# A change to a kernel

A Trainium2 kernel in Tile. Each change is traced through the code before it is run; then its result is given, and at the end why.

## The inputs

From the reference program:

~~~python
D_MODEL = 1024
BATCH = 1
SEQ = 256
DEPTH = 2
DEC_BATCH = 1
DEC_SEQ = 1024
PAST_LEN = 128
N_MIXERS = 2
N_GLA = (DEPTH + 1) // 2
N_SG = DEPTH // 2
GLA_HEADS = 4
GLA_DK = D_MODEL // 2
GLA_DV = D_MODEL
GLA_HK = GLA_DK // GLA_HEADS
GLA_HV = GLA_DV // GLA_HEADS
GLA_RANK = 16
GLA_TAU = 16.0
GLA_CHUNK = 64
SG_CHUNK = 128
SG_GROUPS = 4
SG_WIDTH = D_MODEL
SG_GD = SG_WIDTH // SG_GROUPS
FFN_HIDDEN = -(-8 * D_MODEL // 768) * 256
EPS = 1e-6
kernel_name = 'hybrid_gla_sgu_adaln_encoder'
_first_inputs = setup_inputs
_narrow_inputs = setup_inputs
~~~

The reference program's inputs, by name, type and shape:

~~~text
x_prompt: float32 [1, 256, 1024]
x_sample: float32 [1, 1024, 1024]
c_prompt: float32 [1, 1024]
c_sample: float32 [1, 1024]
norm_g: float32 [2, 4, 1024]
w_ada: float32 [2, 1024, 6144]
b_ada: float32 [2, 6144]
gla_w_in: float32 [1, 1024, 3072]
gla_w_gk1: float32 [1, 2, 1024, 16]
gla_w_gk2: float32 [1, 2, 16, 512]
gla_b_gk: float32 [1, 2, 512]
gla_g_head: float32 [1, 256]
gla_w_out: float32 [1, 1024, 1024]
sg_w_in: float32 [1, 1024, 2048]
sg_b_in: float32 [1, 2048]
sg_ln_g: float32 [1, 1024]
sg_ln_b: float32 [1, 1024]
sg_w_s: float32 [1, 4, 128, 128]
sg_b_s: float32 [1, 4, 128]
sg_w_out: float32 [1, 1024, 1024]
ffn_w_in: float32 [2, 1024, 5632]
ffn_w_out: float32 [2, 2816, 1024]
~~~

## The kernel

This version passes the check below. Parts that the changes do not touch are left out, as marked.

~~~python
from contextlib import ExitStack
import concourse.bass as bass
import concourse.tile as tile
from concourse import mybir
from concourse._compat import with_exitstack
from concourse.masks import make_identity
F32 = mybir.dt.float32
F32R = mybir.dt.float32r
U32 = mybir.dt.uint32
AF = mybir.ActivationFunctionType
ALU = mybir.AluOpType
PSUM = bass.MemoryType.PSUM
DRAM = bass.MemoryType.DRAM
D = 1024
KD = 8
NP = 256
NS = 1024
HID = 2816
NH = HID // 128
HEADS = 4
EPS = 1e-6
GELU_A = 0.7978845608028654
GELU_B = 0.044715 * GELU_A
BLK = {"A": 512, "B": 512, "C": 256}
COND = {"A": 0, "B": 0, "C": 1}
ORDER = ["C", "A", "B"]
DRING = 5
# ... lines 28 to 33 stand in the diff
    tc: tile.TileContext,
    x_prompt, x_sample, c_prompt, c_sample, norm_g, w_ada, b_ada,
    gla_w_in, gla_w_gk1, gla_w_gk2, gla_b_gk, gla_g_head, gla_w_out,
    sg_w_in, sg_b_in, sg_ln_g, sg_ln_b, sg_w_s, sg_b_s, sg_w_out,
    ffn_w_in, ffn_w_out, y_prompt, y_sample,
):
    nc = tc.nc
    pe, act, dve, pool, dma = nc.tensor, nc.scalar, nc.vector, nc.gpsimd, nc.sync.dma_start
    const = ctx.enter_context(tc.tile_pool(name="const", bufs=1))
    hp = ctx.enter_context(tc.tile_pool(name="hp", bufs=1))
    rawp = ctx.enter_context(tc.tile_pool(name="rawp", bufs=3))
    up = ctx.enter_context(tc.tile_pool(name="up", bufs=DRING))
    psp = ctx.enter_context(tc.tile_pool(name="psp", bufs=1, space=PSUM))
    drp = ctx.enter_context(tc.tile_pool(name="drp", bufs=1, space=DRAM))
    uid = [0]
    def nm(s):
        uid[0] += 1
        return f"{s}_{uid[0]}"
    def ps_mm(wide=True):
        ps_mm.i += 1
        if wide and ps_mm.i % 5 >= 2:
            return ps_so()
        return psp.tile([128, 512], F32, tag="mm", bufs=2, name=nm("pmm"))
    ps_mm.i = 0
    def ps_ax():
        return psp.tile([128, 512], F32, tag="ax", bufs=3, name=nm("pax"))
    def ps_so():
        return psp.tile([128, 512], F32, tag="so", bufs=3, name=nm("pso"))
# ... lines 62 to 64 left out
    pool.memset(ones_d, 1.0 / D)
# ... lines 66 to 68 left out
    vec2 = const.tile([128, 96], F32)
    mods = [const.tile([128, 6, 2, 8], F32, name=nm("mods")) for _ in range(2)]
    sct = const.tile([128, 2, 8], F32)
    V_NG, V_GK, V_SGB, V_GH, V_C = 0, 64, 72, 80, 82
    hhi = {b: hp.tile([128, KD, n], F32R, name=nm("hhi" + b)) for b, n in BLK.items()}
    hlo = {b: hp.tile([128, KD, n], F32R, name=nm("hlo" + b)) for b, n in BLK.items()}
# ... lines 75 to 81 stand in the diff
            self.ready = []
            self.pos = 0
            self.n = 0
            self.spare = None
            self.pair = None
        def raw(self, src, shape):
            raw = rawp.tile([128, 1024], F32, tag="raw", name=nm("raw"))
            if shape is None:
                dma(out=raw, in_=src)
            else:
# ... lines 92 to 98 stand in the diff
                hi, lo = both[:, 0, :], both[:, 1, :]
# ... lines 100 to 111 stand in the diff
            elif key[0] == "us":
                w = self.sums()
# ... lines 114 to 132 stand in the diff
        def next(self, key, ahead=2):
            self.ahead(1)
            k, hi, lo = self.ready.pop(0)
            assert k == key, (k, key)
            self.ahead(ahead)
            return hi, lo
    units = Units()
    class Work:
        def __init__(self):
            self.q = []
            self.credit = 0.0
        def push(self, gen):
            self.q.append(gen)
            return gen
        def tick(self, us):
            self.credit += us
            while self.q and self.credit > 0:
                try:
                    self.credit -= next(self.q[0])
                except StopIteration:
                    self.q.pop(0)
            if not self.q:
                self.credit = 0.0
        def drain(self, gen=None):
            while self.q and (gen is None or gen in self.q):
                g = self.q.pop(0)
                for _ in g:
                    pass
                if g is gen:
                    break
            self.credit = 0.0
    vec = Work()
    fill = Work()
    def drain_with(gen, other):
        while gen in vec.q:
            vec.tick(1.0)
            if other is not None:
                next(other, None)
    def tick(us, rate=0.7):
        vec.tick(us * rate)
        fill.tick(us)
    def cols(w, m, width=128, k0=0, kn=KD):
        v = w.rearrange("(k p) m -> p k m", p=128)
        return v[:, k0 : k0 + kn, m : m + width]
    def spec_cols(key, w, c0):
        units.specs.append((key, cols(w, c0), 128))
    def spec_half(key, w, c0, i):
        units.specs.append((key, cols(w, c0, 256, 4 * i, 4), 256))
# ... lines 181 to 183 left out
        spec_cols(("k", h), W_in, 512 + h * 128)
        for i in range(2):
            spec_half(("v", h, i), W_in, 1024 + h * 256, i)
        for i in range(2):
            spec_cols(("r", h, i), W_in, 2048 + h * 256 + i * 128)
    def spec_out(tag, w):
# ... lines 190 to 196 stand in the diff
            spec_cols(("a", L, j), wi, j * 128)
            spec_cols(("b", L, j), wi, HID + j * 128)
        for j in range(NPL, NH):
# ... lines 200 to 211 stand in the diff
    for hf in range(2):
        for i in range(4):
            units.specs.append((("sv", hf, i), cols(sg_w_in[0], 1024 + hf * 512, 512, 2 * i, 2), 512))
    for m in range(1, 8):
        spec_cols(("su", m), sg_w_in[0], m * 128)
    spec_out("so", sg_w_out[0])
    spec_ffn(1)
    def mm3(ps, w, blk, ks=range(KD)):
        hi, lo = w
        for k in ks:
            c = slice(k * 128, (k + 1) * 128)
            pe.matmul(ps, lhsT=hi[:, c], rhs=hhi[blk][:, k, :], start=(k == 0), stop=False)
            pe.matmul(ps, lhsT=hi[:, c], rhs=hlo[blk][:, k, :], start=False, stop=False)
            pe.matmul(ps, lhsT=lo[:, c], rhs=hhi[blk][:, k, :], start=False, stop=(k == KD - 1))
    def mm3_tok(ps, w2, blk, t0):
        i = 0
        for k in range(KD):
            whi, wlo = w2[k // 4]
            c = slice((k % 4) * 256, (k % 4 + 1) * 256)
            t = slice(t0, t0 + 128)
            for l, r in (
                (hhi[blk][:, k, t], whi[:, c]),
                (hlo[blk][:, k, t], whi[:, c]),
                (hhi[blk][:, k, t], wlo[:, c]),
            ):
                pe.matmul(ps, lhsT=l, rhs=r, start=(i == 0), stop=(i == 3 * KD - 1))
                i += 1
    def ada_group(L, g, wp, tag, nb, ahead=0, half=None):
        ps = ps_ax()
        pieces = [(k, hf) for k in range(KD) for hf in ((0,) if half is not None else (0, 1))]
        raws = []
        def load(i):
            k, hf = pieces[i]
            raw = wp.tile([128, 1024], F32, tag=tag, bufs=nb, name=nm("wada"))
            w = w_ada[L, k * 128 : (k + 1) * 128, g * 2048 : (g + 1) * 2048]
# ... lines 247 to 251 left out
        for i, (k, hf) in enumerate(pieces):
# ... lines 253 to 255 left out
            raw = raws[i]
# ... lines 257 to 299 left out
    def sq_add(acc, a, k, p):
        n = a.shape[-1]
        if k == 0:
            act.activation(acc, a, AF.Square)
        else:
            sq = p.tile([128, n], F32, tag="sq", name=nm("sq"))
            act.activation(sq, a, AF.Square)
            dve.tensor_add(acc, acc, sq)
    def rstd_of(acc, n, p, ones=ones_d, exp=False):
# ... lines 309 to 327 left out
    def apply_norm(blk, L, first, xt, r, keep=None, ks=range(KD)):
# ... lines 329 to 331 left out
        last = None
        for k in ks:
# ... lines 334 to 341 left out
            last = (k, u, sh)
# ... lines 343 to 348 left out
    def post_norm(blk, L, first, y, acc, xs, xd, p, acc2=None, pre=None):
# ... lines 350 to 352 left out
        kn = 512 // n
# ... lines 354 to 359 left out
        for k in range(KD):
            if k % kn == 0:
                xk = pre.pop(0)
# ... lines 363 to 376 left out
    def load_piece(p, src, blk, i):
        n = BLK[blk]
        kn = 512 // n
        t = p.tile([128, kn, n], F32, tag="xk", bufs=3, name=nm("xk"))
        dma(out=t, in_=src[blk][:, i * kn : (i + 1) * kn, :])
        return t
    def split_h(blk, k, a):
        act.copy(hhi[blk][:, k, :], a)
        dve.tensor_sub(hlo[blk][:, k, :], a, hhi[blk][:, k, :].bitcast(F32))
    def old_heads(blk, ld, hs=range(6)):
        kn = 512 // BLK[blk]
# ... lines 388 to 397 left out
    gl1 = tc.tile_pool(name="gl1", bufs=1, reuse_waits="tile")
# ... lines 399 to 403 left out
    def vproj(blk, wv, rate=1.0):
        nt = BLK[blk] // 128
        v = (g1p if blk != "B" else glp[0]).tile([128, nt, 256], F32, tag="v" + blk, name=nm("v"))
# ... lines 407 to 413 left out
    with tc.tile_pool(name="st", bufs=1, reuse_waits="tile") as st:
# ... lines 415 to 417 left out
        dma(out=rows1[V_C : V_C + 8, :], in_=c_sample.rearrange("a (k p) -> (a k) p", p=128))
        dma(out=rows1[V_C + 8 : V_C + 16, :], in_=c_prompt.rearrange("a (k p) -> (a k) p", p=128))
        dma(out=rows1[V_NG : V_NG + 64, :], in_=ngr)
        dma(out=rows1[V_GK : V_GK + 8, :], in_=gla_b_gk[0].rearrange("e (h p) -> (e h) p", p=128))
        dma(out=rows1[V_SGB : V_SGB + 8, :], in_=sg_b_in[0, 0:1024].rearrange("(k p) -> k p", p=128))
        dma(out=rows1[V_GH : V_GH + 2, :], in_=gla_g_head[0].rearrange("(k p) -> k p", p=128))
        dma(out=rows2, in_=b_ada.rearrange("l (k p) -> (l k) p", p=128))
# ... lines 425 to 432 left out
        src = {"A": (x_sample[0], 0), "B": (x_sample[0], 512), "C": (x_prompt[0], 0)}
# ... lines 434 to 436 left out
        def load_x(blk, tiles=None, bank=ps_mm):
# ... lines 438 to 443 left out
                a = rawp.tile([128, D], F32, tag="raw", name=nm("xtok"))
# ... lines 445 to 450 left out
                    (act.copy if hf or blk == "B" else dve.tensor_copy)(
                        t[:, 4 * hf : 4 * hf + 4, i * 128 : (i + 1) * 128], ps.rearrange("p (j t) -> p j t", j=4)
                    )
        class STP:
            def tile(self, shape, dt, tag, name):
                return st.tile(shape, dt, tag=tag, bufs=3 if tag == "r" else 2, name=name)
        stp = STP()
        accs = {}
        def norm_b():
            n = BLK["B"]
            acc = st.tile([128, n], F32, tag="accB", bufs=1, name=nm("acc"))
# ... lines 462 to 468 left out
        def squares(blk):
            accs[blk] = st.tile([128, BLK[blk]], F32, tag="acc" + blk, bufs=1, name=nm("acc"))
            for k in range(KD):
                sq_add(accs[blk], xt[blk][:, k, :], k, stp)
        class ADP:
            i = 0
            def tile(self, shape, dt, tag, bufs, name):
                self.i += 1
                return up.tile(shape, dt, tag=("uhi", "ulo")[self.i % 2], name=name)
# ... lines 478 to 485 left out
        raw = rawp.tile([128, 1024], F32, tag="raw", name=nm("raw"))
# ... lines 487 to 505 left out
        def gk1(ps, blk, ks=range(KD)):
# ... lines 507 to 511 left out
            tmp = stp.tile([128, BLK[blk]], F32, tag="sq", name=nm("g1t"))
# ... lines 513 to 522 left out
        def qk(blk, wq, wk, rate=0.7):
# ... lines 524 to 532 left out
        def products(i, blk, n=0):
# ... lines 534 to 569 left out
        vec.drain(gen_b)
        ps = ps_mm(False)
# ... lines 572 to 575 left out
    with tc.tile_pool(name="gl", bufs=1, reuse_waits="tile") as gl:
        glp[0] = gl
        NTQ = 6
# ... lines 579 to 589 left out
        raw = rawp.tile([128, 1024], F32, tag="raw", name=nm("raw"))
# ... lines 591 to 594 left out
        for e in range(2):
            hi, lo = w2[e]
# ... lines 597 to 601 left out
        def tq(n):
            return gl.tile([128, n], F32, tag="tq", bufs=NTQ, name=nm("tq"))
        def prep(h, e, blk, out):
# ... lines 605 to 613 left out
            t1, t2 = tq(n), tq(n)
# ... lines 615 to 623 left out
            if e == 0:
                dve.tensor_tensor_scan(t1, rm, t2, 0.0, ALU.mult, ALU.add)
                last = v1[:, :, 63:64]
            else:
                dve.tensor_tensor_scan(t1[:, ::-1], rm, t2[:, ::-1], 0.0, ALU.mult, ALU.add)
                last = v1[:, :, 0:1]
# ... lines 630 to 643 left out
            t3 = lambda a: a.rearrange("p (t c) -> p t c", c=128)
# ... lines 645 to 652 left out
            j0, j1 = (128, 0) if e == 0 else (0, 1)
# ... lines 654 to 661 left out
        def step(h, e, blk, pr):
# ... lines 663 to 667 left out
            tiles = list(range(nt)) if e == 0 else list(range(nt))[::-1]
# ... lines 669 to 682 left out
            for i in range(nt):
                for j in range(2):
                    c0 = i * 128 + j * 64
# ... lines 686 to 699 left out
            for j, i in enumerate(tiles):
                S = state[e]
                c0 = i * 128
                first = seq_first and j == 0
                last = seq_last and j == nt - 1
# ... lines 705 to 733 left out
            def tile(self, shape, dt, tag, name):
                return tq(shape[1])
        tqp = TQP()
        r_done = set()
        def rproj(h, pairs):
            ws = {}
            for d, blk in pairs:
# ... lines 741 to 744 left out
                hi, lo = ws[d]
# ... lines 746 to 756 left out
        def head_norm(blk):
# ... lines 758 to 760 left out
            acc = tq(n)
# ... lines 762 to 791 left out
        def old_load(blk):
            kn = 512 // BLK[blk]
# ... lines 794 to 799 left out
        RATES = (
# ... lines 801 to 803 left out
        for h in range(HEADS):
            if h > 0:
# ... lines 806 to 808 left out
                vec.drain()
# ... lines 810 to 819 left out
            vec.drain()
            fill.drain()
            pairs = [(d, b) for b in ORDER for d in range(2)] if h == 3 else [(d, b) for d in range(2) for b in ORDER]
            fill.push(rproj(h, pairs))
            for i, (e, blk) in enumerate(STEPS):
# ... lines 825 to 827 left out
                rate = RATES[h == 3][e][blk]
# ... lines 829 to 850 left out
            fill.drain()
# ... lines 852 to 856 left out
        vec.drain()
    gl1.__exit__(None, None, None)
    yp = ctx.enter_context(tc.tile_pool(name="yp", bufs=1, reuse_waits="tile"))
    bt = ctx.enter_context(tc.tile_pool(name="bt", bufs=2, reuse_waits="tile"))
    vec.push(old_heads("B", lambda k: load_piece(bt, og_dr[0], "B", k)))
    class Halves:
        def __init__(self, tiles, per):
            self.tiles, self.per = tiles, per
# ... lines 865 to 867 left out
    def ypart(blk, h, dt=F32, shape=None):
        return yp.tile(shape or [128, 4 if blk != "C" else KD, BLK[blk]], dt, tag=f"y{blk}{h}", name=nm("y"))
    def ytile(blk):
        hs = (0, 1) if blk != "C" else (0,)
        return Halves([ypart(blk, h) for h in hs], KD // len(hs))
    def acc_tile(blk):
        return bt.tile([128, BLK[blk]], F32, tag="acc" + blk, bufs=1, name=nm("acc"))
    y_of = {}
    def out_proj(tag, L, xs, xd):
        gens = {}
        for p, blks in enumerate((["C", "A"], ["B"])):
            ys = {b: ytile(b) for b in blks}
            acc = {b: acc_tile(b) for b in blks}
            if p == 0:
                order = [(m, "C") for m in range(4)] + [(m, "A") for m in range(4)]
# ... lines 883 to 886 left out
            for m, b in order:
                if m not in w:
                    w[m] = units.next((tag, p, m), 1 if p == 0 and m < 4 else 2)
                ps = ps_mm()[:, : BLK[b]]
                mm3(ps, w[m], b)
                act.copy(ys[b][:, m, :], ps)
                sq_add(acc[b], ys[b][:, m, :], m, bt)
                tick(5.2 * BLK[b] / 512, 1.0 if p else 0.9)
            if p == 0:
                vec.drain()
                fill.drain()
                units.ahead(2)
            y_of.update(ys)
            for b in blks:
                gens[b] = boundary(b, L, True, ys[b], acc[b], xs, xd)
                if p == 0:
                    vec.push(gens[b])
        return gens
    def boundary(blk, L, first, y, acc, xs, xd):
        if xd is None:
            yield from post_norm(blk, L, first, y, acc, xs, xd, bt)
            return
        acc2 = acc_tile(blk)
        yield from post_norm(blk, L, first, y, acc, xs, xd, bt, acc2)
        yield 1.5
# ... lines 912 to 920 stand in the diff
            dve.tensor_sub(lo, t[:, i, :], hi.bitcast(F32))
        def combos(ya, yb):
            a0, a1, b0, b1 = ya.tiles + yb.tiles
            sh = [col(md, 3, 0, 4 + i) for i in range(4)]
            dsh = bt.tile([128, 4], F32, tag="dsh", bufs=1, name=nm("dsh"))
            dve.tensor_sub(dsh, md[:, 3, 0, 4:8], md[:, 3, 0, 0:4])
            for i in range(4):
                dve.tensor_sub(b0[:, i, :], a0[:, i, :], b0[:, i, :])
                yield 0.7
                dve.scalar_tensor_tensor(out=a0[:, i, :], in0=a1[:, i, :], scalar=dsh[:, i : i + 1], in1=a0[:, i, :], op0=ALU.add, op1=ALU.subtract)
                yield 0.7
                dve.scalar_tensor_tensor(out=a1[:, i, :], in0=a1[:, i, :], scalar=sh[i], in1=b0[:, i, :], op0=ALU.add, op1=ALU.subtract)
                yield 0.7
                dve.scalar_tensor_tensor(out=b1[:, i, :], in0=b1[:, i, :], scalar=sh[i], in1=a1[:, i, :], op0=ALU.add, op1=ALU.subtract)
                yield 0.7
            for i in range(4):
                split_t(b0, hhi["A"][:, i, :], hlo["A"][:, i, :], i)
                yield 0.7
            T[2] = ypart("B", 0, F32R), ypart("C", 0, F32R, [128, 4, 512])
            T[3] = tuple(fp.tile([128, 4, 512], F32R, tag=f"t3{p}", name=nm("t3")) for p in "hl")
            for n, t in ((2, a1), (3, a0)):
# ... lines 942 to 951 stand in the diff
            hi, lo = w
            xh, xl = x
            for k in range(4):
                c = slice((4 * half + k) * 128, (4 * half + k + 1) * 128)
# ... lines 956 to 974 stand in the diff
            ada = None
            if L == 0 and blk == "B":
                ada = ada_group(1, 0, rawp, "raw", 3, 2)
            drain_with(gens_in[blk], ada)
            if ada is not None:
                fill.push(ada)
            if blk == "A":
                vec.push(gens_in["B"])
            if blk == "B":
                tp = vec.push(combos(*(y_of[b] for b in "AB")))
            for j in range(NPL):
# ... lines 986 to 998 stand in the diff
            a, c = ps_so(), ps_ax()
            t1 = bt.tile([128, 512], F32, tag="t", name=nm("c11"))
            u2 = bt.tile([128, 512], F32, tag="r", name=nm("u2"))
            seven(a, wa, 0, x_part("B", 0), True)
            act.copy(t1, a)
            tick(2.7, 0.7)
            seven(c, wa, 1, x_part("B", 1), True)
            dve.tensor_add(t1, t1, c)
            act.activation(t1, t1, AF.Silu)
            tick(2.7, 0.7)
            units.ahead(2)
            pc = ps_ax()[:, :256]
            mm3(pc, wa, "C")
            sc = bt.tile([128, 256], F32, tag="xk", bufs=3, name=nm("sc"))
            act.activation(sc, pc, AF.Silu)
            tick(2.9, 0.7)
            seven(a, ws, 1, T[2], False)
            act.copy(u2, a)
            tick(2.7, 0.7)
            b = psp.tile([128, 512], F32, tag="mm", bufs=2, name=nm("pmm"))
            seven(b, ws, 0, x_part("A", 0), True)
            c22 = bt.tile([128, 512], F32, tag="sq", name=nm("c22"))
            act.copy(c22, b)
# ... lines 1022 to 1116 stand in the diff
            dma(out=t, in_=src_row.partition_broadcast(128))
            return t
        bv = bc_row(sg_b_in[0, 1024:2048], 1024)
        lng = bc_row(sg_ln_g[0], 1024)
        bsb = sg.tile([128, 4, 128], F32)
        dma(out=bsb.rearrange("p g t -> p (g t)"), in_=sg_b_s[0].rearrange("g t -> (g t)").partition_broadcast(128))
# ... lines 1123 to 1125 left out
        def gelu2(x, out):
            w = x.shape[-1]
            t = bt.tile([128, w], F32, tag="sq", name=nm("ge"))
# ... lines 1129 to 1134 left out
        def sv_proj(hf, blk, wv, rate=0.8):
            nt = BLK[blk] // 128
            if blk not in vv:
                parts = ytile(blk).tiles
                vv[blk] = Halves([t.rearrange("p k n -> p (k n)").rearrange("p (t d) -> p t d", d=1024) for t in parts], 2)
            v = vv[blk]
            c = slice(hf * 512, (hf + 1) * 512)
            for i in range(nt):
                ps = ps_mm()
                t = slice(i * 128, (i + 1) * 128)
                for k in range(KD):
                    whi, wlo = wv[k // 2]
                    w = slice((k % 2) * 512, (k % 2 + 1) * 512)
                    pe.matmul(ps, lhsT=hhi[blk][:, k, t], rhs=whi[:, w], start=(k == 0), stop=False)
                    pe.matmul(ps, lhsT=hlo[blk][:, k, t], rhs=whi[:, w], start=False, stop=False)
                    pe.matmul(ps, lhsT=hhi[blk][:, k, t], rhs=wlo[:, w], start=False, stop=(k == KD - 1))
# ... lines 1151 to 1179 left out
        def ln_apply(blk, half, lnb):
            v = vv[blk]
            mv, rs = mvs[blk]
            c = slice(half * 512, (half + 1) * 512)
# ... lines 1184 to 1187 left out
        us = {}
        def u_pre(m, blk, w):
            n = BLK[blk]
            ps = ps_mm()[:, :n]
# ... lines 1192 to 1194 left out
            us[m, blk] = u
        def u_gelu(m):
            for blk in ORDER:
                gelu2(us[m, blk], us[m, blk])
                yield 1.3 * BLK[blk] / 512
        raw = rawp.tile([128, 1024], F32, tag="raw", name=nm("raw"))
        dma(out=raw[:, 0:512].rearrange("p (g s) -> p g s", g=4), in_=sg_w_s[0].rearrange("g t s -> t g s"))
        pw = ps_ax()
        for g in range(4):
            pe.transpose(pw[:, g * 128 : (g + 1) * 128], raw[:, g * 128 : (g + 1) * 128], ident)
        dve.tensor_copy(wst.rearrange("p g t -> p (g t)"), pw)
        w_u0 = units.next(("su", 0), 2)
        w0 = [units.next(("sv", 0, i), (2, 1, 1, 0)[i]) for i in range(4)]
        for blk in ORDER:
            ada = ada_group(1, 1, rawp, "raw", 3, 2) if blk == "B" else None
            drain_with(nxt[blk], ada)
# ... lines 1211 to 1218 stand in the diff
                units.ahead(1)
            sv_proj(0, blk, w0)
        for blk in ORDER:
            vec.push(gelu_v(blk, 0))
        vec.push(u_gelu(0))
        w1 = [units.next(("sv", 1, i), (2, 1, 1, 0)[i]) for i in range(4)]
        for ib, blk in enumerate(ORDER):
            sv_proj(1, blk, w1)
            vec.push(gelu_v(blk, 1))
            vec.push(ln_stats(blk))
        lnb = bc_row(sg_ln_b[0], 1024)
        for half in range(2):
            for blk in ORDER:
                vec.push(ln_apply(blk, half, lnb))
        def u_proj(m, blk, w):
            u_pre(m, blk, w)
            u = us[m, blk]
            gelu2(u, u)
            tick(5.2 * BLK[blk] / 512, 0.7)
        def spatial(m, blk, spill=True):
# ... lines 1239 to 1241 left out
            ps = ps_ax()[:, :n]
            for i in range(nt):
                pe.matmul(ps[:, i * 128 : (i + 1) * 128], lhsT=vv[blk][:, i, m * 128 : (m + 1) * 128], rhs=wst[:, g, :], start=True, stop=True)
            t = bt.tile([128, n], F32, tag="t", name=nm("sp"))
# ... lines 1246 to 1249 left out
            u = us[m, blk]
            dve.scalar_tensor_tensor(out=u, in0=u, scalar=0.5, in1=t, op0=ALU.mult, op1=ALU.mult)
            if spill:
                dma(out=og_dr[1][blk][:, m, :], in_=u)
        def reload(blk):
            n = BLK[blk]
            kn = 512 // n
            pre = [load_piece(bt, og_dr[1], blk, 0)]
            yield 0.3
            for i in range(6 // kn):
# ... lines 1260 to 1262 left out
                for j in range(kn):
                    split_h(blk, i * kn + j, a[:, j, :])
                    yield 0.6 * n / 512
        def tail(blk):
            for m in (6, 7):
                spatial(m, blk, spill=False)
                split_h(blk, m, us[m, blk])
                yield 2.0 * BLK[blk] / 512
        for m in range(1, 6):
            w = units.next(("su", m))
            if m == 1:
                for blk in ORDER:
                    u_pre(1, blk, w)
                    tick(5.2 * BLK[blk] / 512, 1.0)
                while len(vec.q) > 3:
                    vec.drain(vec.q[0])
                vec.q.insert(0, u_gelu(1))
            else:
                for blk in ORDER:
                    u_proj(m, blk, w)
            if m == 2:
                vec.drain(vec.q[0]) if len(vec.q) > 3 else None
            if m == 5:
                vec.drain()
            for blk in ORDER:
                spatial(m - 1, blk)
        for blk in ORDER:
            spatial(5, blk)
        w67 = [units.next(("su", m)) for m in (6, 7)]
        for blk in ORDER:
            for m in (6, 7):
                u_proj(m, blk, w67[m - 6])
            vec.push(reload(blk))
            vec.push(tail(blk))
        vec.drain()
# ... lines 1298 to 1307 stand in the diff
        def rows_out(blk, y):
            d, o = dst[blk]
            for i in range(BLK[blk] // 128):
                ot = rawp.tile([128, D], F32, tag="raw", name=nm("ot"))
                for hf in range(2):
                    emit(blk, y, i, ot, hf)
                    yield 0.7
                dma(out=d[o + i * 128 : o + (i + 1) * 128, :], in_=ot)
        def rows_c():
            ts = []
            for hf in range(2):
                t = rawp.tile([128, 4, 256], F32, tag="raw", name=nm("xc"))
# ... lines 1320 to 1326 stand in the diff
                    for j in range(4):
                        pe.transpose(ps[:, j * 128 : (j + 1) * 128], ts[hf][:, j, i * 128 : (i + 1) * 128], ident)
                    act.copy(ots[i][:, hf * 512 : (hf + 1) * 512], ps)
                    yield 0.6
            fin["ots"] = ots
        def rows_y(y, tiles, ks):
            for k in ks:
                for i, ps in enumerate(tiles):
                    pe.transpose(ps[:, (k % 4) * 128 : (k % 4 + 1) * 128], y[:, k, i * 128 : (i + 1) * 128], ident)
        def ffn1_each(blk, m, y):
            if blk != "C":
                return
            act.activation(y[:, m, :], y[:, m, :], AF.Copy, scale=col(mods[1], 5, 1, m))
            if m == 6:
                vec.drain(fin["rows_c"])
                fin["t0"] = [ps_ax() for _ in range(2)]
                rows_y(y, fin["t0"], range(4))
        def finish_c(y, acc):
            d, o = dst["C"]
            ots = fin["ots"]
            t1 = [ps_mm() for _ in range(2)]
            rows_y(y, t1, range(4, 7))
            ms = ps_ax()[:, 0:2]
            for i in range(2):
                pe.matmul(ms[:, i : i + 1], lhsT=acc[:, i * 128 : (i + 1) * 128], rhs=ones_d[:, 0:1], start=True, stop=True)
            rows_y(y, t1, [7])
            r = newton(ms, 2, fp)
            for hf, ts in enumerate((fin["t0"], t1)):
                for i, ps in enumerate(ts):
                    c = slice(hf * 512, (hf + 1) * 512)
                    dve.scalar_tensor_tensor(out=ots[i][:, c], in0=ps, scalar=r[:, i : i + 1], in1=ots[i][:, c], op0=ALU.mult, op1=ALU.add)
                    dma(out=d[o + i * 128 : o + (i + 1) * 128, c], in_=ots[i][:, c])
        fin = {}
        def ffn1_done(blk, y, acc):
            fin[blk] = y
            if blk == "C":
                vec.drain()
                finish_c(y, acc)
                return
            vec.push(post_norm(blk, 1, False, y, acc, x_dr[3], None, bt))
# ... lines 1367 to 1374 stand in the diff
    "x_prompt", "x_sample", "c_prompt", "c_sample", "norm_g", "w_ada", "b_ada",
    "gla_w_in", "gla_w_gk1", "gla_w_gk2", "gla_b_gk", "gla_g_head", "gla_w_out",
    "sg_w_in", "sg_b_in", "sg_ln_g", "sg_ln_b", "sg_w_s", "sg_b_s", "sg_w_out",
    "ffn_w_in", "ffn_w_out",
]
_OUTS = [((1, 256, 1024), "float32"), ((1, 1024, 1024), "float32")]
def kernel(**inputs):
# ... lines 1382 to 1388 left out
    for name in _INS:
        a = _np.ascontiguousarray(inputs[name])
        arrays[f"in_{name}_dram"] = a
        args.append(nc.dram_tensor(f"in_{name}_dram", a.shape, _mybir.dt.from_np(a.dtype), kind="ExternalInput").ap())
    for i, (shape, dtype) in enumerate(_OUTS):
        dt = _mybir.dt.from_np(_np.dtype(dtype))
        args.append(nc.dram_tensor(f"out_{i}_dram", shape, dt, kind="ExternalOutput").ap())
# ... lines 1396 to 1399 left out
~~~

## The check

Each version is built for the chip and then run in the instruction-level simulator with its race detector on. The run must end, and the outputs must be finite and agree with the reference within bounds. A version can fail by a data race, a semaphore race, a deadlock, NaN or inf, wrong values, a read of memory that it has not written, or a refusal by the build. The simulator fills memory that was never written with NaN and refuses most reads of bytes that still belong to an earlier tile. Tile gives a tile its slot at its first write; tiles of one tag take their slots in the order in which the code first writes them, while other ready work may be reordered; a deadlock over slots is found when the kernel is built.

## Change 1, to the kernel above

~~~diff
--- before.py
+++ after.py
@@ -28,6 +28,8 @@
 END_RATE = 1.05
 VR = 1.2
 NPL = 2
+NK = NH // 2
+RUNS = "1674253"
 @with_exitstack
 def encoder_kernel(
     ctx: ExitStack,
@@ -75,7 +77,9 @@
     x_dr = [{b: drp.tile([128, KD, n], F32, name=nm("xdr" + b)) for b, n in BLK.items()} for _ in range(4)]
     r_dr = [{b: drp.tile([128, 2, n], F32, name=nm("rdr" + b)) for b, n in BLK.items()} for _ in range(2)]
     og_dr = [{b: drp.tile([128, KD, n], F32, name=nm("ogdr" + b)) for b, n in BLK.items()} for _ in range(2)]
-    g_dr = [{b: drp.tile([128, NH, n], F32, name=nm("gdr" + b)) for b, n in BLK.items()} for _ in range(2)]
+    g_dr = [drp.tile([128, NH, 256], F32, name=nm("gdr")) for _ in range(2)]
+    t_dr = [{o: drp.tile([128, NK, 512], F32, name=nm("tdr" + o)) for o in RUNS} for _ in range(2)]
+    s_dr = [drp.tile([128, NK, 4, 512], F32, name=nm("sdr")) for _ in range(2)]
     class Units:
         def __init__(self):
             self.specs = []
@@ -92,7 +96,7 @@
                 a, b = src.shape[1], src.shape[2]
                 dma(out=raw[:, : a * b].rearrange("p (a b) -> p a b", b=b), in_=src)
             return raw
-        def parts(self, raw, pair=False):
+        def parts(self, raw, pair=False, n=1024):
             self.n += pair
             if pair and self.n % 6 == 0:
                 both = self.spare()
@@ -100,12 +104,13 @@
             else:
                 hi = up.tile([128, 1024], F32R, tag="uhi", name=nm("uhi"))
                 lo = up.tile([128, 1024], F32R, tag="ulo", name=nm("ulo"))
-            act.copy(hi, raw)
-            dve.tensor_sub(lo, raw, hi.bitcast(F32))
+            act.copy(hi[:, :n], raw[:, :n])
+            dve.tensor_sub(lo[:, :n], raw[:, :n], hi[:, :n].bitcast(F32))
             return hi, lo
         def load(self):
             key, src, shape = self.specs[self.pos]
             self.pos += 1
+            n = 1024
             if key[0] == "ua":
                 self.pair = [self.raw(x, 128) for x in src]
                 w = self.pair[0]
@@ -114,19 +119,22 @@
             elif key[0] == "ub":
                 w = self.pair[1]
             elif key[0] == "ut":
-                w = self.sum[:, 2:4, :].rearrange("p s c -> p (s c)")
+                w = self.pair[0]
             else:
                 w = self.raw(src, shape)
-            self.ready.append((key, *self.parts(w, key[0][0] == "u")))
+                if shape is not None:
+                    n = src.shape[1] * src.shape[2]
+            self.ready.append((key, *self.parts(w, key[0][0] == "u", n)))
         def sums(self):
             a, b = self.pair
-            s = self.sum = self.sum_tile()
+            s = self.sum_tile()
             a1, a2, b1, b2 = a[:, 0:512], a[:, 512:1024], b[:, 0:512], b[:, 512:1024]
-            dve.tensor_add(s[:, 0, :], b1, b2)
-            dve.tensor_sub(s[:, 1, :], s[:, 0, :], a1)
-            dve.tensor_sub(s[:, 2, :], a1, b1)
-            dve.tensor_sub(s[:, 3, :], a2, s[:, 1, :])
-            return s[:, 0:2, :].rearrange("p s c -> p (s c)")
+            s1, s2 = s[:, 0, :], s[:, 1, :]
+            dve.tensor_add(s1, b1, b2)
+            dve.tensor_sub(s2, s1, a1)
+            dve.tensor_sub(a1, a1, b1)
+            dve.tensor_sub(a2, a2, s2)
+            return s.rearrange("p s c -> p (s c)")
         def ahead(self, n):
             while len(self.ready) < n and self.pos < len(self.specs):
                 self.load()
@@ -190,7 +198,12 @@
         for p in range(2):
             for m in range(8):
                 spec_cols((tag, p, m), w, m * 128)
-    CHUNKS = [(0, 2)] + [(j, 4) for j in range(2, NH, 4)]
+    CEND = 4
+    def part_w(L, o, k, n):
+        if o in "124":
+            w = ffn_w_out[L].rearrange("(k t p) (h c) -> t h p k c", t=2, p=128, h=2)
+            return w[0 if o == "1" else 1, 1 if o == "4" else 0][:, k : k + n, :]
+        return s_dr[L][:, k : k + n, "6735".index(o), :]
     def spec_ffn(L):
         wi, wo = ffn_w_in[L], ffn_w_out[L]
         for j in range(NPL):
@@ -200,12 +213,20 @@
             pair = (cols(wi, j * 128), cols(wi, HID + j * 128))
             for u in ("ua", "us", "ub", "ut"):
                 units.specs.append(((u, L, j), pair, None))
-        for j0, kn in CHUNKS[:-1]:
-            w = 1024 // kn
-            for m0 in range(0, 1024, w):
-                units.specs.append((("o", L, j0, m0), cols(wo, m0, w, j0, kn), w))
-        for j in range(CHUNKS[-1][0], NH):
-            units.specs.append((("o", L, j), wo[j * 128 : (j + 1) * 128, :], None))
+        def runs(ops):
+            for o in ops:
+                for k in range(0, NK, 2):
+                    units.specs.append((("p", L, o, k), part_w(L, o, k, min(2, NK - k)), 512))
+        def rows():
+            for j in range(NH):
+                units.specs.append((("o", L, j), wo[j * 128 : (j + 1) * 128, :], None))
+        if L == 0:
+            runs(RUNS[:5])
+            rows()
+            runs(RUNS[5:])
+        else:
+            runs(RUNS)
+            rows()
     spec_out("go", gla_w_out[0])
     spec_ffn(0)
     spec_cols(("su", 0), sg_w_in[0], 0)
@@ -912,9 +933,9 @@
         r = rstd_of(acc2, BLK[blk], bt)
         yield 2.3 * BLK[blk] / 512
         yield from apply_norm(blk, L if first else L + 1, not first, y, r)
-    def ffn_in(L, gens_in, fp):
+    def ffn_in(L, gens_in, fp, t_in):
         md = mods[L]
-        gd = g_dr[L]
+        td = t_dr[L]
         T = {}
         def split_t(t, hi, lo, i):
             act.copy(hi, t[:, i, :])
@@ -942,10 +963,42 @@
                 for i in range(4):
                     split_t(t, T[n][0][:, i, :], T[n][1][:, i, :], i)
                     yield 0.7
+        def combo4(yb):
             T[4] = ypart("A", 1, F32R), fp.tile([128, 4, 512], F32R, tag="t4l", name=nm("t4"))
             for i in range(4):
-                split_t(b1, T[4][0][:, i, :], T[4][1][:, i, :], i)
+                split_t(yb.tiles[1], T[4][0][:, i, :], T[4][1][:, i, :], i)
                 yield 0.7
+        def rights(k, a, b, c, d):
+            for o, t in (("1", a), ("2", c), ("3", d)):
+                dma(out=td[o][:, k, :], in_=t)
+            x = bt.tile([128, 512], F32, tag="r", name=nm("x"))
+            dve.tensor_sub(x, b, a)
+            dma(out=td["5"][:, k, :], in_=x)
+            yield 1.4
+            dve.tensor_sub(b, d, b)
+            dma(out=td["7"][:, k, :], in_=b)
+            yield 1.4
+            dve.tensor_add(a, b, a)
+            dma(out=td["6"][:, k, :], in_=a)
+            yield 1.4
+            dve.tensor_sub(c, a, c)
+            dma(out=td["4"][:, k, :], in_=c)
+            yield 1.4
+        def lefts():
+            w = ffn_w_out[L].rearrange("(k t p) (h c) -> k p t h c", t=2, p=128, h=2)
+            for k in range(NK):
+                for c0 in (0, 256):
+                    t = both[:, 2:4, :].rearrange("p i (u c) -> p (i u) c", u=2)
+                    for i in range(2):
+                        dma(out=t[:, 2 * i : 2 * i + 2, :], in_=w[k][:, i, :, c0 : c0 + 256])
+                    yield 5.0
+                    dve.tensor_add(t[:, 3, :], t[:, 1, :], t[:, 3, :])
+                    dve.tensor_sub(t[:, 1, :], t[:, 0, :], t[:, 1, :])
+                    yield 1.0
+                    dve.tensor_sub(t[:, 0, :], t[:, 3, :], t[:, 0, :])
+                    dve.tensor_sub(t[:, 2, :], t[:, 2, :], t[:, 0, :])
+                    dma(out=s_dr[L][:, k, :, c0 : c0 + 256], in_=t)
+                    yield 3.0
         def x_part(blk, h):
             return tuple(t[blk][:, 4 * h : 4 * h + 4, :] for t in (hhi, hlo))
         def seven(ps, w, half, x, start):
@@ -956,19 +1009,21 @@
                 for l, r in ((hi, xh), (hi, xl), (lo, xh)):
                     pe.matmul(ps, lhsT=l[:, c], rhs=r[:, k, :], start=start, stop=(k == 3 and l is lo), skip_group_check=True)
                     start = False
-        def store(blk, j, s):
-            dma(out=gd[blk][:, j, :], in_=s)
-        def plain(blk, j, w, part, s=None):
+        def store_c(j, s):
+            dma(out=g_dr[L][:, j, :], in_=s)
+        def plain(blk, j, w, part, s):
             n = BLK[blk]
-            ps = (ps_mm() if s is None or blk != "C" else ps_ax())[:, :n]
+            ps = (ps_mm() if part == 0 or blk != "C" else ps_ax())[:, :n]
             mm3(ps, w, blk)
             if part == 0:
-                s = bt.tile([128, n], F32, tag="sq", name=nm("s"))
                 act.activation(s, ps, AF.Silu)
             else:
                 dve.tensor_mul(s, s, ps)
-                store(blk, j, s)
-            return s
+                if blk == "C":
+                    store_c(j, s)
+        first = fp.tile([128, 4, 512], F32, tag="t4l", name=nm("g0"))
+        first_c = fp.tile([128, NPL, 256], F32, tag="t3h", name=nm("gc"))
+        place = {"A": first[:, 0:2, :], "B": first[:, 2:4, :], "C": first_c}
         ua, ub = [], []
         for ib, blk in enumerate(ORDER):
             us_ = 5.4 * BLK[blk] / 512
@@ -986,13 +1041,19 @@
                 if ib == 0:
                     ua.append(units.next(("a", L, j), 2))
                     ub.append(units.next(("b", L, j), 1))
-                s = plain(blk, j, ua[j], 0)
+                s = place[blk][:, j, :]
+                plain(blk, j, ua[j], 0, s)
                 tick(us_, 0.8)
                 plain(blk, j, ub[j], 1, s)
                 tick(us_, 0.8)
         vec.drain(tp)
+        vec.push(rights(0, *(first[:, i, :] for i in (0, 2, 1, 3))))
+        vec.push(combo4(y_of["B"]))
+        vec.drain()
         units.spare = lambda: ypart("B", 1, F32R, [128, 2, 1024])
-        units.sum_tile = lambda: ypart("A", 0)
+        both = ypart("A", 0)
+        units.sum_tile = lambda: both[:, 0:2, :]
+        fill.push(lefts())
         for j in range(NPL, NH):
             last = j == NH - 1
             wa, ws, wb, wt = [units.next((u, L, j), 0) for u in ("ua", "us", "ub", "ut")]
@@ -1022,95 +1083,173 @@
             tick(2.7, 0.7)
             if not last:
                 units.ahead(3)
+            else:
+                t_in(2, 2)
+            vec.drain()
             seven(a, wt, 0, T[3], False)
             dve.tensor_add(c22, c22, a)
             tick(2.7, 0.7)
             pc = ps_ax()[:, :256]
             mm3(pc, wb, "C")
             dve.tensor_mul(sc, sc, pc)
-            store("C", j, sc)
+            store_c(j, sc)
             tick(2.9, 0.7)
-            if last:
-                gl = vec.push(g_load(L, 0))
-            else:
+            if not last:
                 units.ahead(4)
             seven(a, wb, 1, T[4], False)
-            dve.tensor_mul(t1, t1, a)
-            store("B", j, t1)
+            gb = t1 if j % 2 else bt.tile([128, 512], F32, tag="accB", bufs=1, name=nm("gb"))
+            dve.tensor_mul(gb, t1, a)
             tick(2.7, 0.7)
             seven(b, wt, 1, x_part("A", 1), False)
             t2 = bt.tile([128, 512], F32, tag="xk", bufs=3, name=nm("c12"))
             dve.tensor_add(t2, u2, b)
             act.activation(t2, t2, AF.Silu)
-            dve.tensor_mul(t2, t2, c22)
-            store("A", j, t2)
+            ga = t2 if j % 2 else bt.tile([128, 512], F32, tag="accA", bufs=1, name=nm("ga"))
+            dve.tensor_mul(ga, t2, c22)
+            if j % 2:
+                vec.push(rights(j // 2, *even, ga, gb))
+            else:
+                even = ga, gb
             tick(2.7, 0.7)
+        vec.drain()
+        fill.drain()
         units.ahead(2)
-    def g_load(L, c):
-        j0, kn = CHUNKS[c]
-        for blk in ("B", "A", "C"):
-            n = BLK[blk]
-            per = 512 // n
-            for i in range(0, kn, per):
-                t = bt.tile([128, per, n], F32, tag="xk", bufs=3, name=nm("gk"))
-                dma(out=t, in_=g_dr[L][blk][:, j0 + i : j0 + i + per, :])
-                yield 0.1
-                for q in range(per):
-                    split_h(blk, (j0 + i + q) % 8, t[:, q, :])
-                    yield 0.7 * n / 512
-    def ffn_out(L, done, each=None):
-        ys, acc = {b: ytile(b) for b in BLK}, {}
-        def product(ws, blk, m, c, at):
-            j0, kn = CHUNKS[c]
-            n = BLK[blk]
-            ps = ps_mm()[:, :n]
-            for i in range(kn):
-                hi, lo, cs = at(i)
-                k = (j0 + i) % 8
-                pe.matmul(ps, lhsT=hi[:, cs], rhs=hhi[blk][:, k, :], start=(i == 0), stop=False)
-                pe.matmul(ps, lhsT=hi[:, cs], rhs=hlo[blk][:, k, :], start=False, stop=False)
-                pe.matmul(ps, lhsT=lo[:, cs], rhs=hhi[blk][:, k, :], start=False, stop=(i == kn - 1))
-            yk = ys[blk][:, m, :]
-            if c == 0:
-                act.copy(yk, ps)
+    class Rights:
+        def __init__(self, L):
+            self.L, self.got, self.n, self.pool = L, [], 0, None
+        def upto(self, loads, splits):
+            last = NK * len(RUNS)
+            while self.n + len(self.got) < min(loads, last):
+                i = self.n + len(self.got)
+                t = (bt if self.pool is None else self.pool).tile(
+                    [128, 512], F32, tag="xk" if self.pool is None else "tl", bufs=3 if self.pool is None else 4, name=nm("tl"))
+                dma(out=t, in_=t_dr[self.L][RUNS[i // NK]][:, i % NK, :])
+                self.got.append(t)
+            while self.n < min(splits, last):
+                t = self.got.pop(0)
+                hi, lo = self.place(self.n)
+                act.copy(hi, t)
+                dve.tensor_sub(lo, t, hi.bitcast(F32))
+                self.n += 1
+        def place(self, i):
+            return hhi["B"][:, i % 8, :], hlo["B"][:, i % 8, :]
+    def ffn_out(L, rights, pool_, done, each=None):
+        ys, acc, n_sq = {b: ytile(b) for b in BLK}, {}, {b: 0 for b in BLK}
+        rights.pool = pool_
+        count = [0]
+        def squares(blk, m):
+            if n_sq[blk] == 0:
+                acc[blk] = acc_tile(blk)
+            sq_add(acc[blk], ys[blk][:, m, :], n_sq[blk], bt)
+            n_sq[blk] += 1
+        def out(o, m, ps):
+            a, b = ys["A"], ys["B"]
+            lo, up = (slice(None), m, slice(None)), (slice(None), 4 + m, slice(None))
+            if o == "1":
+                act.copy(a[lo], ps)
+            elif o == "6":
+                dve.tensor_add(b[lo], a[lo], ps)
+            elif o == "7":
+                dve.tensor_add(b[up], b[lo], ps)
+            elif o == "4":
+                dve.tensor_sub(a[up], b[up], ps)
+                squares("A", 4 + m)
+            elif o == "2":
+                dve.tensor_add(a[lo], a[lo], ps)
+                squares("A", m)
+            elif o == "5":
+                dve.tensor_add(b[lo], b[lo], ps)
+                dve.tensor_add(b[up], b[up], ps)
+                squares("B", 4 + m)
             else:
-                dve.tensor_add(yk, yk, ps)
-        for c, (j0, kn) in enumerate(CHUNKS[:-1]):
-            vec.drain()
-            gl = vec.push(g_load(L, c + 1))
-            w = 1024 // kn
-            for m0 in range(0, 1024, w):
-                u = units.next(("o", L, j0, m0), 2)
-                for blk in ("B", "A", "C"):
-                    for m in range(m0 // 128, (m0 + w) // 128):
-                        cs = lambda i, m=m: (*u, slice(i * w + m * 128 - m0, i * w + m * 128 - m0 + 128))
-                        product(u, blk, m, c, cs)
-                        tick(0.69 * kn * BLK[blk] / 512, 0.7)
-        vec.drain()
-        c = len(CHUNKS) - 1
-        j0, kn = CHUNKS[c]
-        us = [units.next(("o", L, j0 + i), 3 - i) for i in range(kn)]
-        for blk in ["A", "B", "C"] if L == 1 else ORDER:
-            acc[blk] = acc_tile(blk)
-            rate = END_RATE if each is not None and blk == "C" else 0.7
+                dve.tensor_add(b[lo], b[lo], ps)
+                squares("B", m)
+        def run(o):
+            banks = [ps_mm() for _ in range(4)]
+            for k in range(NK):
+                i = count[0]
+                rights.upto(i + 8, i + 5)
+                if k % 2 == 0:
+                    hi, lo = units.next(("p", L, o, k), 2)
+                th, tl = rights.place(i)
+                for m, ps in enumerate(banks):
+                    c = slice(k % 2 * 512 + m * 128, k % 2 * 512 + (m + 1) * 128)
+                    pe.matmul(ps, lhsT=hi[:, c], rhs=th, start=(k == 0), stop=False)
+                    pe.matmul(ps, lhsT=hi[:, c], rhs=tl, start=False, stop=False)
+                    pe.matmul(ps, lhsT=lo[:, c], rhs=th, start=False, stop=(k == NK - 1))
+                    if k == NK - 1:
+                        out(o, m, ps)
+                count[0] += 1
+                tick(2.7, 0.7)
+        got = []
+        def c_load(loads, splits):
+            while len(got) < min(loads, NK):
+                t = pool_.tile([128, 2, 256], F32, tag="tl", bufs=4, name=nm("gk"))
+                dma(out=t, in_=g_dr[L][:, 2 * len(got) : 2 * len(got) + 2, :])
+                got.append([t, False])
+            for i in range(min(splits, NK)):
+                if not got[i][1]:
+                    for q in range(2):
+                        split_h("C", (2 * i + q) % 8, got[i][0][:, q, :])
+                    got[i][1] = True
+        def c_mm(ps, w, cs, k, start, stop):
+            hi, lo = w
+            th, tl = hhi["C"][:, k % 8, :], hlo["C"][:, k % 8, :]
+            pe.matmul(ps, lhsT=hi[:, cs], rhs=th, start=start, stop=False, skip_group_check=True)
+            pe.matmul(ps, lhsT=hi[:, cs], rhs=tl, start=False, stop=False, skip_group_check=True)
+            pe.matmul(ps, lhsT=lo[:, cs], rhs=th, start=False, stop=stop, skip_group_check=True)
+        def run_c():
+            y = ys["C"]
+            n = NH - (CEND if each is not None else 0)
+            banks = [ps_mm() for _ in range(4)]
+            for k in range(n):
+                c_load(k // 2 + 4, k // 2 + 3)
+                w = units.next(("o", L, k), 2)
+                for m in range(KD):
+                    ps = banks[m // 2][:, m % 2 * 256 : m % 2 * 256 + 256]
+                    c_mm(ps, w, slice(m * 128, (m + 1) * 128), k, k == 0 and m % 2 == 0, k == n - 1)
+                    if k == n - 1:
+                        if m % 2:
+                            act.copy(y.tiles[0][:, m - 1 : m + 1, :].rearrange("p m n -> p (m n)"), banks[m // 2])
+                            if each is None:
+                                for i in (m - 1, m):
+                                    squares("C", i)
+                tick(2.9, 0.7)
+            if each is None:
+                return
+            ws = [units.next(("o", L, n + i), 3 - i) for i in range(CEND)]
             for m in range(KD):
-                product(us, blk, m, c, lambda i: (*us[i], slice(m * 128, (m + 1) * 128)))
-                sq_add(acc[blk], ys[blk][:, m, :], m, bt)
-                if each is not None:
-                    each(blk, m, ys[blk])
-                tick(0.69 * kn * BLK[blk] / 512, rate)
-            done(blk, ys[blk], acc[blk])
+                ps = ps_mm()[:, :256]
+                for i in range(CEND):
+                    c_mm(ps, ws[i], slice(m * 128, (m + 1) * 128), n + i, i == 0, i == CEND - 1)
+                dve.tensor_add(y[:, m, :], y[:, m, :], ps)
+                squares("C", m)
+                each("C", m, y)
+                tick(2.9 * CEND / 8, END_RATE)
+        for o in RUNS[:5]:
+            run(o)
+        done("A", ys["A"], acc["A"])
+        if each is None:
+            run_c()
+            done("C", ys["C"], acc["C"])
+        for o in RUNS[5:]:
+            run(o)
+        done("B", ys["B"], acc["B"])
+        if each is not None:
+            run_c()
+            done("C", ys["C"], acc["C"])
         units.ahead(3)
     gens = out_proj("go", 0, x_dr[0], x_dr[1])
     units.ahead(3)
     nxt = {}
     def ffn0_done(blk, y, acc):
         nxt[blk] = boundary(blk, 0, False, y, acc, x_dr[1], x_dr[2])
-        if blk != "B":
-            vec.push(nxt[blk])
+        vec.push(nxt[blk])
+    rights = Rights(0)
     with tc.tile_pool(name="f0", bufs=1, reuse_waits="tile") as fp:
-        ffn_in(0, gens, fp)
-    ffn_out(0, ffn0_done)
+        ffn_in(0, gens, fp, rights.upto)
+    with tc.tile_pool(name="o0", bufs=1, reuse_waits="tile") as fo:
+        ffn_out(0, rights, fo, ffn0_done)
     with tc.tile_pool(name="sg", bufs=1, reuse_waits="tile") as sg:
         def bc_row(src_row, n):
             t = sg.tile([128, n], F32, tag="bc", bufs=2, name=nm("bc"))
@@ -1211,8 +1350,6 @@
             if ada is not None:
                 fill.push(ada)
                 fill.push(ada_group(1, 2, rawp, "raw", 3))
-            if blk == "A":
-                vec.push(nxt["B"])
             u_pre(0, blk, w_u0)
             tick(5.2 * BLK[blk] / 512, 0.7)
             if blk == "B":
@@ -1298,10 +1435,13 @@
         fill.drain()
     gens = out_proj("so", 1, x_dr[2], x_dr[3])
     units.ahead(3)
+    rights = Rights(1)
     with tc.tile_pool(name="f1", bufs=1, reuse_waits="tile") as fp:
+        ffn_in(1, gens, fp, rights.upto)
+    with tc.tile_pool(name="o1", bufs=1, reuse_waits="tile") as fp:
         dst = {"A": (y_sample[0], 0), "B": (y_sample[0], 512), "C": (y_prompt[0], 0)}
         def emit(blk, y, i, ot, hf):
-            ps = ps_mm()
+            ps = ps_ax()
             for j in range(4):
                 pe.transpose(ps[:, j * 128 : (j + 1) * 128], y[:, hf * 4 + j, i * 128 : (i + 1) * 128], ident)
             act.copy(ot[:, hf * 512 : (hf + 1) * 512], ps)
@@ -1320,7 +1460,7 @@
                 dma(out=t, in_=x_dr[3]["C"][:, 4 * hf : 4 * hf + 4, :])
                 ts.append(t)
             yield 2.0
-            ots = [fp.tile([128, D], F32, tag=f"t3{p}", name=nm("ot")) for p in "hl"]
+            ots = [fp.tile([128, D], F32, tag=f"ot{i}", name=nm("ot")) for i in range(2)]
             for hf in range(2):
                 for i in range(2):
                     ps = ps_ax()
@@ -1367,8 +1507,7 @@
             if blk == "B":
                 fin["rows_c"] = vec.push(rows_c())
             vec.push(rows_out(blk, y))
-        ffn_in(1, gens, fp)
-        ffn_out(1, ffn1_done, ffn1_each)
+        ffn_out(1, rights, fp, ffn1_done, ffn1_each)
         fill.drain()
         vec.drain()
 _INS = [
~~~

### Trace

1. Hunks in order.
 - Constants: NK=11, RUNS="1674253".
 - DRAM: `g_dr` only for C; new `t_dr`, `s_dr`.
 - `parts` gains width n. `sums` works in place in raw tile a, and `ut` reads `self.pair[0]`.
 - `spec_ffn`: seven runs of six "p" units, plus 22 rows.
 - `ffn_in`: `combo4`, `rights`, `lefts`, `first` (tag t4l), `first_c` (t3h), `both` (yA0), ga/gb (accA/accB or t/xk).
 - `Rights`: t_dr loads (xk, then tl) into hhi/hlo B.
 - `ffn_out`: four-bank runs and `run_c`.
 - Tail: nxt["B"] is pushed at once; pools o0, o1; `emit` on the ax tag; ots tags.

2. `sums`. s1=b1+b2, s2=s1-a1, then `dve.tensor_sub(a1, a1, b1)` and a2=a2-s2. Does anything still need the old a? `ua` has already been split from it, `ub` reads only b, and `ut` wants (a1-b1, a2-s2), which a now holds. Tile orders the in-place writes behind the `ua` split. The values equal the old rows 2 and 3.

3. Unit widths. At k=10, `min(2, NK - k)` is 1, so src is [128,1,512] and n=512. Only hi[:, :512] is written. `run` at k=10 uses `k % 2 * 512` = 0, columns 0..511. Nothing unwritten is read. At k=0 n=1024, and k=1 reads 512..1023 of the same unit.

4. Is the seven-product algebra right? In `lefts`, index 2i+u is (t=i, h=u): 0=A11, 1=A21, 2=A12, 3=A22. The steps give t3=A21+A22=S1, t1=A11-A21=S3, t0=S1-A11=S2, t2=A12-S2=S4. `"6735".index(o)` maps 6→S2, 7→S3, 3→S4, 5→S1. `part_w` gives 1→A11, 2→A12, 4→A22. `rights` with a,b,c,d = B11,B12,B21,B22 stores 5=b-a, 7=d-b, 6=d-b+a, 4=T2-c.
 `out`: a.lo=M1; b.lo=M1+M6=U2; b.up=U2+M7=U3; a.up=U3-M4=C21; a.lo+=M2=C11; b.lo+=M5 and b.up+=M5=C22; b.lo+=M3=C12. These are the Winograd sums. The first call takes first rows 0,2,1,3 = A j0, B j0, A j1, B j1; later calls give (ga0,gb0,ga1,gb1). The order matches.

5. `first`/`first_c` sharing tags with T[4] and T[3]. first_c is finished in block C, before `combos` is pushed at B, so t3h follows its last DMA. `rights(0)` precedes `combo4` in vec, so t4l low parts come after the last reader of `first`. Both tags order write after release in program order.

6. `both` takes tag yA0, as `sum_tile` did. `vec.drain()` stands before it, so a0's readers are done. `combo4` reads yB1 before the spare is first asked for: each layer makes 80 counted parts, and the early `ua` of layer 1 is count 81, not divisible by 6. Sums use rows 0:2 and lefts rows 2:4, so they do not overlap.

7. Live tiles over j. even at j=2 sits in accA and accB; at j=3 ga=t2 (xk), gb=t1 (t). `rights(1)` is drained in j=4 before the new gb. By then xk holds t2(3), sc(4): two of three. Tag t holds t1(3), t1(4): two of two. Tag r holds u2 and x. At j=21, `t_in(2, 2)` takes two xk tiles beside sc(21), three in all; both are split before t2(21), and sc is stored before it too. j=21 pushes rights(10), and the drain after the loop completes k=0..10.

8. Does `t_in` overwrite hhi B too early? It writes slots 0 and 1 after `seven(a, wa, 0, x_part("B", 0), True)` and the second B half. Later products use T[3], T[4], A and C. Tile holds the write behind those matmuls. t_dr["1"] rows 0 and 1 come from rights(0) and rights(1), earlier in code.

9. s_dr before its readers. `fill.drain()` precedes `units.ahead(2)`, and even earlier prefetch reaches only run "1", which reads the weights directly. Run "6" is six units later. DRAM tiles are tracked, so its load waits for lefts' DMA.

10. `Rights.upto(i + 8, i + 5)` at i=0: n=2, so six loads (2..7) on tag tl with bufs=4 before any split. Deadlock? Load 6 waits for a slot; the split of tile 2 depends only on its DMA and on free hhi B columns, so it goes on and frees the slot. Steady state: 4 tiles. Splits reach i+4, and the slot overwritten mod 8 is that of i-4, already used.

11. Layer 0's `run_c` follows count 55, where tiles 59, 60, 61 are loaded but unsplit, leaving one tl slot. `c_load(4, 3)` writes four tiles. c0 takes the slot, its `split_h` needs only hhi C, and its release serves c1. The splits of 59..61 are also ready, writing hhi B columns 3..5, last read at counts 51..53. Nothing they wait on depends on a c tile, so no cycle forms.

12. C columns: at k=0 six j are split (0..5); at k=16 the split reaches j=21, column 5, overwriting j=13. At k=17 columns 1..5 are still needed and intact. The tail with CEND=4 reads j=18..21. Unit order is 18 rows then four, matching `rows()`.

13. PSUM in `run_c`. Two 256-column groups share a bank with `k == 0 and m % 2 == 0` as start. The Trainium skill's PSUM page says a first matmul clears the written bits of the whole bank and a later one without it overwrites where the bit is clear. m even starts, m odd overwrites its clear half, then all accumulate. The copy is at odd m of the last k. For `run`, four consecutive `ps_mm` calls use at most two mm and three so banks, all distinct.

14. Ends. L0 order: five runs, rows, two runs; `ffn_out` without `each` does the same. In L1 all runs precede rows. nxt queue A, C, B: `drain_with` ticks the head until its gen leaves. Boundary A writes hhi A, free here; B's comes after the last run. In L1, rows_c is drained at m=6 before `fin["ots"]`; t0 holds two ax banks, leaving the third for `emit` and `ms`. `fp` is o1 by the time rows_c runs.

15. The raw tag now holds a until `ut`. Lines of `ada_group` are left out; the printed ones load ahead and then consume `raws[i]`, and nothing printed makes that wait on `ut`.

16. Space: o0 adds 8 KiB after f0 closes, o1 16 KiB after f1, both below the four-tile pools they replace. Forecast: no fault followed to a failure. The riskiest new access is the tl tag shared by pending B tiles and C tiles; the independent `split_h` release closes it.

Verdict before the run: it passes the check (chance of passing: 79 in 100).

### Result

The version passed the check. It also gave the right result on a Trainium2 chip.

## Why change 1 passed

A near version deadlocked:

~~~text
DeadlockException: Deadlock detected!
Tile pso_3296_23053 (needed by I-23054, InstMatmult from kernel.py::1447) is waiting for a slot of tag 'so' of pool 'psp' (bufs=3); all of that tag's slots are held by pso_3232_22620, pso_3233_22621, pso_3234_22622.
Tile pmm_3309_23147 (needed by I-23148, InstMatmult from kernel.py::1447) is waiting for a slot of tag 'mm' of pool 'psp' (bufs=2); all of that tag's slots are held by pmm_3231_22619, pmm_3304_23109.
If the tiles on a line above must be live at the same time, raise bufs= for their tag or give some of them another tag.
  line 1536, in kernel: with _tile.TileContext(nc) as tc:
~~~

From that version to this one:

~~~diff
--- before.py
+++ after.py
@@ -1133,6 +1133,5 @@
                 self.n += 1
         def place(self, i):
-            blk, k = ("B", "A")[i // 8 % 2], i % 8
-            return hhi[blk][:, k, :], hlo[blk][:, k, :]
+            return hhi["B"][:, i % 8, :], hlo["B"][:, i % 8, :]
     def ffn_out(L, rights, pool_, done, each=None):
         ys, acc, n_sq = {b: ytile(b) for b in BLK}, {}, {b: 0 for b in BLK}
@@ -1443,5 +1442,5 @@
         dst = {"A": (y_sample[0], 0), "B": (y_sample[0], 512), "C": (y_prompt[0], 0)}
         def emit(blk, y, i, ot, hf):
-            ps = ps_mm()
+            ps = ps_ax()
             for j in range(4):
                 pe.transpose(ps[:, j * 128 : (j + 1) * 128], y[:, hf * 4 + j, i * 128 : (i + 1) * 128], ident)
~~~

The riskiest point is PSUM slots, not the `tl` tag. `run` and the first loop of `run_c` take `banks = [ps_mm() for _ in range(4)]` and keep all four until the last k. `ps_mm` draws on five slots, two `mm` and three `so`, so one is left. In layer 1, `done("A", ...)` queues `rows_out`, and each `tick` may run `emit` inside a run. With `ps = ps_ax()` those transposes use the separate three-slot tag, which the held banks never touch.

The near version has `ps = ps_mm()` there. It differs also in `place`, which put every second group of eight tiles in `hhi["A"]` and `hlo["A"]`; that takes no PSUM slot, and the message names no such tile. Its message shows pmm_3231 and pso_3232 to pso_3234, four consecutive names matching `banks`, holding all `so` slots and one `mm`. The other `mm` slot is held by the later tile pmm_3304, whose source line the message does not give. Two tiles wait: pso_3296 and pmm_3309, both from the `pe.transpose` of `emit`.

The return edge is not printed. Likely it is the `raw` tag: `ot` and the weight units share three slots, first written in code order. A stuck `ot` then holds back the loads whose matmuls must finish before the banks are freed. The rule on slots and write order comes from the builder's stated behaviour. The message shows the held slots.

The trace in hindsight. The forecast was right. No step decided it on the main risk. Step 13 showed the four banks distinct but did not ask what else draws on `ps_mm` while they are held. Step 14 placed `emit` on `ax` beside t0's two banks without comparing it with the held `mm` and `so` slots. Step 16 miscounts in "both below the four-tile pools they replace": the printed layer pools have three tags, `t3h`, `t3l` and `t4l`, 8 KiB each, 24 KiB in all, so the 8 KiB of o0 and the 16 KiB counted for o1 are still below that. Step 16's `tl` tag was not what broke. The pass settles the `tl`, `sums`, Winograd and bank-start doubts. Step 15 rested on left-out lines of `ada_group`.

To carry over. When a change makes a loop hold several PSUM slots across many ticks, list every generator those ticks can run and check that any which takes a slot of the same tags has a slot left and can free it without waiting for the held ones, especially one whose output tile shares a tag with the loop's own loads.
